# A change to a kernel

A Trainium2 kernel in Tile for eight cores. Each change is traced through the code before it is run; then its result is given, and at the end why.

## The inputs

From the reference program:

~~~python
D_MODEL = 1024
BATCH = 1
SEQ = 4096
DEPTH = 1
CHUNK = 64
MIX_WIDTH = D_MODEL
POOL_WIDTH = MIX_WIDTH // 2
ATTN_WIDTH = MIX_WIDTH - POOL_WIDTH
POOL_WINDOWS = (2, 4, 8, 16)
N_POOL_GROUPS = len(POOL_WINDOWS)
POOL_GROUP_DIM = POOL_WIDTH // N_POOL_GROUPS
HEAD_DIM = 64
N_HEADS = ATTN_WIDTH // HEAD_DIM
LEFT_CHUNKS = 8
BAND = (LEFT_CHUNKS + 1) * CHUNK
MAX_REL = 64
N_REL = 2 * MAX_REL + 1
IN_PROJ_WIDTH = 2 * POOL_WIDTH + 4 * ATTN_WIDTH
EPS = 1e-6
MASK_VALUE = -1e30
kernel_name = "hybrid_pool_chunkattn_block"
_drawn_inputs = setup_float32
def setup_float32(seed: int = 0) -> dict:
    key = jax.random.key(0)
    ks = jax.random.split(key, 9)
    x = jax.random.normal(ks[0], (BATCH, SEQ, D_MODEL), jnp.float32)
    norm_gain = 1.0 + 0.02 * jax.random.normal(ks[1], (DEPTH, D_MODEL), jnp.float32)
    w_in = jax.random.normal(ks[2], (DEPTH, D_MODEL, IN_PROJ_WIDTH), jnp.float32) * D_MODEL ** -0.5
    pool_w = jax.random.normal(ks[3], (DEPTH, N_POOL_GROUPS, POOL_GROUP_DIM, POOL_GROUP_DIM), jnp.float32) * POOL_GROUP_DIM ** -0.5
    pool_scale = 1.0 + 0.02 * jax.random.normal(ks[4], (DEPTH, POOL_WIDTH), jnp.float32)
    rel_bias = 0.5 * jax.random.normal(ks[5], (DEPTH, N_HEADS, N_REL), jnp.float32)
    w_out = jax.random.normal(ks[6], (DEPTH, MIX_WIDTH, D_MODEL), jnp.float32) * MIX_WIDTH ** -0.5
    final_norm_gain = 1.0 + 0.02 * jax.random.normal(ks[7], (D_MODEL,), jnp.float32)
    return {"x": x, "norm_gain": norm_gain, "w_in": w_in, "pool_w": pool_w,
            "pool_scale": pool_scale, "rel_bias": rel_bias, "w_out": w_out,
            "final_norm_gain": final_norm_gain}
def setup_float32(seed=0):
    import zlib
    import numpy as np
    out = dict(_drawn_inputs(seed))
    spreads = {}
    factors = {'norm_gain': 5.269, 'pool_scale': 8.0, 'rel_bias': 4.543, 'final_norm_gain': 2.862}
    for name, (base, spread) in spreads.items():
        noise = np.random.default_rng([zlib.crc32(name.encode()), seed]).standard_normal(out[name].shape)
        drawn = base * np.exp(spread * noise) if base else spread * noise
        out[name] = __import__('jax').numpy.asarray(drawn.astype(out[name].dtype))
    for name, factor in factors.items():
        out[name] = (out[name] * factor).astype(out[name].dtype)
    return out
def setup_inputs():
    return {k: jnp.asarray(v).astype(jnp.bfloat16) for k, v in setup_float32(0).items()}
~~~

## The kernel

This version passes the check below.

~~~python
from contextlib import ExitStack
import numpy as np
from concourse import bass, mybir
from concourse.libnrt import (
    PhysicalAddress,
    get_dma_mask_from_physical,
    logical_to_physical_core_id,
)
from concourse.masks import make_identity
BF = mybir.dt.bfloat16
F32 = mybir.dt.float32
ACTF = mybir.ActivationFunctionType
ALU = mybir.AluOpType
AX = mybir.AxisListType
ENG = mybir.EngineType
NEG = -1e30
def input_shard_spec():
    return {"x": (None, ("core_a", "core_b", "hbm"), None)}
def _peer(arm, r):
    lg = arm.logical - arm.logical % 8 + r
    phys = logical_to_physical_core_id(lg, arm.node_id_4)
    pa = PhysicalAddress.from_phys(phys, node_id=arm.node_id_4)
    return pa, get_dma_mask_from_physical(arm.pa.phys, phys)
def _engines(arm, src, dst):
    lg = arm.logical - arm.logical % 8
    a = logical_to_physical_core_id(lg + src, arm.node_id_4)
    b = logical_to_physical_core_id(lg + dst, arm.node_id_4)
    return bin(get_dma_mask_from_physical(a, b)).count("1")
def _tables():
    mask = np.zeros((8, 8, 2, 16), np.float32)
    for core in range(8):
        for c in range(8):
            loc = 8 + c
            for kc in range(16):
                ok = loc - 8 <= kc <= loc and (core > 0 or kc >= 8)
                far = kc <= loc - 2 - (c % 2)
                mask[core, c, 0, kc] = 0.0 if ok else NEG
                mask[core, c, 1, kc] = 1.0 if ok and far else 0.0
    onehot = np.zeros((8, 4, 8, 64), np.float32)
    for c in range(8):
        onehot[c, :, c] = 1.0
    onehot = onehot.astype(mybir.dt.np(BF)).reshape(8, 4, 512)
    cnt = np.zeros((8, 65), np.float32)
    for core in range(8):
        for g in range(4):
            w = 2 << g
            for t in range(16):
                cnt[core, g * 16 + t] = 1.0 / (min(w, t + 1) if core == 0 else w)
        cnt[core, 64] = 0.0 if core == 0 else 1.0
    return mask, onehot, cnt
def kernel(tc, ins, outs):
    nc = tc.nc
    x, w_in, w_out = ins["x"], ins["w_in"], ins["w_out"]
    out = outs[0]
    pid = nc.sync.partition_id()
    mask_np, onehot_np, cnt_np = _tables()
    mask_d = nc.inline_tensor(mask_np, name="mask_tab")
    onehot_d = nc.inline_tensor(onehot_np, name="onehot_tab")
    cnt_d = nc.inline_tensor(cnt_np, name="cnt_tab")
    e_d = nc.dram_tensor("bias_ext", [8, 320], BF)
    with (
        tc.sbuf_pool(name="const", bufs=1) as cp,
        tc.sbuf_pool(name="wts", bufs=3) as wp,
        tc.sbuf_pool(name="work", bufs=2) as sp,
        tc.psum_pool(name="ps", bufs=1) as pp,
        ExitStack() as ctx,
    ):
        ctx.enter_context(
            tc.manual_schedule(engines={ENG.PE, ENG.Activation, ENG.DVE, ENG.Pool, ENG.SP})
        )
        def ct(shape, dt, name):
            return cp.tile(shape, dt, name=name)
        xt = [ct([128, 1024], BF, f"xt{t}") for t in range(4)]
        gain = ct([128, 1024], BF, "gain")
        def load_x(t):
            nc.sync.dma_start(out=xt[t][:], in_=x[0, t * 128 : (t + 1) * 128, :])
        wsec = {}
        def load_w(name, c0, parts=1):
            w = wp.tile([128, 8, 512], BF, name=f"w_{name}", tag="w")
            src = w_in[0, :, c0 : c0 + 512].rearrange("(k p) c -> p k c", p=128)
            n = 8 // parts
            for i in range(parts):
                nc.sync.dma_start(out=w[:, i * n : (i + 1) * n, :], in_=src[:, i * n : (i + 1) * n, :])
            wsec[name] = w
        mk = ct([128, 2, 16], F32, "mk")
        cnt = ct([128, 65], F32, "cnt")
        b0 = ct([128, 8], BF, "b0")
        rb = ct([8, 129], BF, "rb")
        pw = ct([128, 4, 128], BF, "pw")
        psc = ct([128, 4], BF, "psc")
        wo = ct([128, 8, 1024], BF, "wo")
        gf = ct([128, 1024], BF, "gf")
        R = ct([128, 8, 192], BF, "R")
        Kh = ct([128, 2, 4, 512], BF, "Kh")
        Ko = ct([128, 2, 4, 512], BF, "Ko")
        Qz = ct([128, 2, 4, 512], BF, "Qz")
        Vh = ct([128, 4, 8, 65], BF, "Vh")
        Vo = ct([128, 4, 8, 65], BF, "Vo")
        pvx = ct([128, 4, 528], BF, "pvx")
        pvs = ct([128, 4, 16], BF, "pvs")
        pvh = ct([128, 4, 16], BF, "pvh")
        xT = ct([128, 8, 512], BF, "xT")
        yT = ct([128, 8, 512], BF, "yT")
        sg = ct([128, 8, 512], BF, "sg")
        rtile = [ct([128, 7, 1024], BF, f"recv{t}") for t in range(4)]
        halves = ((0, 64), (1, 0))
        load_x(0)
        nc.sync.dma_start(out=gain[:], in_=ins["norm_gain"][0].partition_broadcast(128))
        load_x(1)
        load_w("v", 2048, 2)
        load_x(2)
        load_x(3)
        for r0 in (0, 64):
            nc.sync.dma_start(out=mk[r0 : r0 + 8], in_=mask_d[bass.ds(pid, 1)].rearrange("a r m k -> (a r) m k"))
        nc.sync.dma_start(out=b0[:], in_=ins["rel_bias"][0, :, 0].partition_broadcast(128))
        load_w("k", 1536)
        nc.sync.dma_start(out=rb[:], in_=ins["rel_bias"][0])
        load_w("pv", 0)
        ident = ct([128, 128], BF, "ident")
        make_identity(nc, ident[:])
        mhalf = ct([128, 1], F32, "mhalf")
        nc.gpsimd.memset(mhalf[:], -0.5)
        for par, r0 in halves:
            nc.vector.memset(Kh[r0 : r0 + 64, par], 0.0)
        def rstd(ss):
            ms = sp.tile([128, 1], F32, name="ms", tag="ms", bufs=4)
            nc.gpsimd.tensor_scalar(
                out=ms[:], in0=ss, scalar1=1.0 / 1024, scalar2=1e-6, op0=ALU.mult, op1=ALU.add
            )
            rs = sp.tile([128, 1], F32, name="rs", tag="rs", bufs=4)
            nc.gpsimd.tensor_tensor(out=rs[:], in0=ms[:], in1=mhalf[:], op=ALU.pow)
            return rs
        xns = {}
        sss = {}
        def square(t):
            sq = sp.tile([128, 1024], BF, name="sq", tag="sq", bufs=1)
            ss = sp.tile([128, 1], F32, name="ss", tag="ss", bufs=4)
            nc.scalar.activation(out=sq[:], in_=xt[t][:], func=ACTF.Square, accum_out=ss[:])
            sss[t] = ss
        def normalize(t):
            rs = rstd(sss[t][:])
            xn = sp.tile([128, 1024], BF, name="xn", tag="xn", bufs=2)
            for c in (slice(0, 512), slice(512, 1024)):
                nc.vector.scalar_tensor_tensor(
                    out=xn[:, c], in0=xt[t][:, c], scalar=rs[:], in1=gain[:, c], op0=ALU.mult, op1=ALU.mult
                )
            xns[t] = xn
        def flip(t):
            for hf in range(2):
                tp = pp.tile([128, 4, 128], BF, name="tp", tag="S", bufs=2)
                for k in range(4):
                    kk = hf * 4 + k
                    nc.tensor.transpose(tp[:, k, :], xns[t][:, kk * 128 : (kk + 1) * 128], ident[:])
                nc.scalar.copy(xT[:, hf * 4 : hf * 4 + 4, t * 128 : (t + 1) * 128], tp[:])
        def values(t):
            ps = pp.tile([128, 512], F32, name="pj", tag="pj", bufs=2)
            for k in range(8):
                if k == 4 and t < 3:
                    flip(t + 1)
                nc.tensor.matmul(
                    ps[:], xT[:, k, t * 128 : (t + 1) * 128], wsec["v"][:, k, :],
                    start=(k == 0), stop=(k == 7),
                )
            nc.vector.tensor_copy(Vo[:, t, :, 0:64], ps[:].rearrange("p (h d) -> p h d", d=64))
        square(0)
        normalize(0)
        square(1)
        normalize(1)
        flip(0)
        square(2)
        normalize(2)
        square(3)
        values(0)
        normalize(3)
        for t in range(1, 4):
            values(t)
        nc.vector.memset(Vo[:, :, :, 64:65], 2.0)
        nc.sync.dma_start(out=cnt[:], in_=cnt_d[bass.ds(pid, 1), :].rearrange("a n -> (a n)").partition_broadcast(128))
        nc.sync.dma_start(out=pw[:], in_=ins["pool_w"][0].rearrange("g c d -> c g d"))
        nc.sync.dma_start(out=psc[:], in_=ins["pool_scale"][0].rearrange("(g d) -> d g", d=128))
        load_w("q", 1024)
        nc.sync.dma_start(out=wo[:], in_=w_out[0].rearrange("(k p) c -> p k c", p=128))
        nc.sync.dma_start(out=gf[:], in_=ins["final_norm_gain"][:].partition_broadcast(128))
        ext = ct([8, 320], BF, "ext")
        psh = ct([128, 4], F32, "psh")
        aux = ct([128, 4, 16], F32, "aux")
        def clear(buf):
            return [lambda par=par, r0=r0: nc.vector.memset(buf[r0 : r0 + 64, par], 0.0) for par, r0 in halves]
        def bias_rows():
            nc.vector.tensor_copy(ext[:, 0:127], rb[:, 0:1].to_broadcast([8, 127]))
            nc.vector.tensor_copy(ext[:, 127:256], rb[:])
            nc.vector.tensor_copy(ext[:, 256:320], rb[:, 128:129].to_broadcast([8, 64]))
            nc.vector.tensor_scalar(out=psh[:], in0=psc[:], scalar1=0.5, scalar2=None, op0=ALU.mult)
            for par, r0 in halves:
                a = slice(r0, r0 + 8)
                bb = b0[a, :].rearrange("p (j two) -> p j two", two=2)[:, :, par : par + 1].to_broadcast([8, 4, 16])
                nc.vector.tensor_tensor(
                    out=aux[a], in0=mk[a, 1:2, :].to_broadcast([8, 4, 16]), in1=bb, op=ALU.mult
                )
                nc.vector.tensor_tensor(
                    out=aux[a], in0=aux[a], in1=mk[a, 0:1, :].to_broadcast([8, 4, 16]), op=ALU.add
                )
        def spread(buf, k0, eng):
            def one(par, r0):
                a = slice(r0, r0 + 8)
                eng(
                    buf[a, par].rearrange("p j (c s) -> p j c s", s=64),
                    aux[a, :, k0 : k0 + 8].unsqueeze(3).to_broadcast([8, 4, 8, 64]),
                )
            return [lambda par=par, r0=r0: one(par, r0) for par, r0 in halves]
        def bias_tables():
            for par, r0 in halves:
                nc.sync.dma_start(out=Qz[r0 : r0 + 8, par], in_=onehot_d[:, :, :])
            nc.sync.dma_start(out=e_d[:, :], in_=ext[:])
            e_ap = e_d[:, :]
            nc.sync.dma_start(
                out=R[:], in_=bass.AP(e_ap.tensor, e_ap.offset, [[1, 128], [320, 8], [1, 192]])
            )
            load_w("ag", 2560)
        kh_rows = spread(Kh, 0, nc.vector.tensor_copy)
        ko_rows = spread(Ko, 8, nc.vector.tensor_copy)
        chores = clear(Ko) + clear(Qz)
        chores += [lambda: (bias_rows(), bias_tables(), ko_rows[0]()), ko_rows[1]] + kh_rows
        anti = ct([128, 128], BF, "anti")
        nc.gpsimd.memset(anti[:], 0.0)
        nc.gpsimd.affine_select(
            out=anti[:], in_=anti[:], compare_op=ALU.not_equal, fill=1.0,
            base=-127, pattern=[[1, 128]], channel_multiplier=1,
        )
        halo = [Vh[:], Kh[0:64, 0], Kh[64:128, 1], pvh[:]]
        with tc.collective(
            replica_groups=[list(range(8))],
            shared_outs=halo + [r[:] for r in rtile],
            sems=7,
        ) as cc:
            def send_next(moves, sem, wait):
                for arm in tc.SwitchCoreId([ENG.Pool], n=128):
                    me = arm.logical % 8
                    pa, m = _peer(arm, (me + 1) % 8)
                    kw = dict(remote_sem=sem, pid=pa.pnc, routing_id=pa.rid, dma_engine_mask=m)
                    for dst, src in moves:
                        cc.remote_dma(dst, src, **kw)
                    if wait:
                        n = _engines(arm, (me + 7) % 8, me)
                        cc.wait_inc(sem, wait[0] * n, acquire=wait[1])
            def proj(name, m, evac):
                box = []
                def part(i):
                    if i == 0:
                        box.append(pp.tile([128, 512], F32, name="pj", tag="pj", bufs=2))
                    ps = box[0]
                    for k in range(4 * i, 4 * i + 4):
                        nc.tensor.matmul(
                            ps[:], wsec[name][:, k, m * 128 : (m + 1) * 128], xT[:, k, :],
                            start=(k == 0), stop=(k == 7),
                        )
                    if i == 1:
                        evac(ps)
                return [lambda: part(0), lambda: part(1)]
            def run(parts):
                for p in parts:
                    p()
            def put_k(j):
                def f(ps):
                    nc.scalar.copy(Ko[0:64, 0, j, :], ps[0:64, :])
                    nc.vector.tensor_copy(Ko[64:128, 1, j, :], ps[64:128, :])
                return f
            send_next([(Vh[:], Vo[:])], cc.sems[4], None)
            for j in range(4):
                run(proj("k", j, put_k(j)))
                chores.pop(0)()
            def put_pv(g):
                def f(ps):
                    nc.scalar.copy(pvx[:, g, 16:528], ps[:])
                return f
            send_next(
                [(Kh[0:64, 0], Ko[0:64, 0]), (Kh[64:128, 1], Ko[64:128, 1])], cc.sems[4], (3, halo[0:3])
            )
            for g in range(4):
                run(proj("pv", g, put_pv(g)))
                if chores:
                    chores.pop(0)()
            nc.vector.tensor_copy(pvs[:], pvx[:, :, 512:528])
            send_next([(pvh[:], pvs[:])], cc.sems[5], (1, [pvh[:]]))
            load_w("pg", 512)
            def put_q(j):
                def f(ps):
                    nc.scalar.mul(Qz[0:64, 0, j, :], ps[0:64, :], 0.125)
                    nc.vector.tensor_scalar(
                        out=Qz[64:128, 1, j, :], in0=ps[64:128, :], scalar1=0.125, scalar2=None, op0=ALU.mult
                    )
                return f
            for j in range(3):
                run(proj("q", j, put_q(j)))
            now = [0]
            pre, post = {}, {}
            def later(d, n, f):
                d.setdefault(now[0] + n, []).append(f)
            def put_gate(slot):
                def f(ps):
                    th = sp.tile([128, 512], F32, name="th", tag="th")
                    def mul():
                        nc.vector.scalar_tensor_tensor(
                            out=sg[:, slot, :], in0=th[:], scalar=1.0, in1=ps[:], op0=ALU.add, op1=ALU.mult
                        )
                        if slot < 4:
                            nc.vector.tensor_tensor(
                                out=yT[:, slot, :], in0=yT[:, slot, :], in1=sg[:, slot, :], op=ALU.mult
                            )
                    later(pre, 1, lambda: nc.scalar.activation(out=th[:], in_=ps[:], func=ACTF.Tanh, scale=0.5))
                    later(post, 1, mul)
                return f
            def put_q_later(j):
                return lambda ps: later(pre, 1, lambda: put_q(j)(ps))
            tiles, probs, avs, flips = {}, {}, {}, {}
            def tok(t):
                return slice(t * 128, (t + 1) * 128)
            def scores(i):
                t, h = i // 8, i % 8
                j, par = h // 2, h % 2
                nh = 512 - 128 * t
                S = pp.tile([128, 2, 512], F32, name="S", tag="S", bufs=2)
                for bank, b_lo, b_hi in ((0, 0, 320), (1, 320, 640)):
                    for lo, hi, buf, off in ((0, nh, Kh, 128 * t), (nh, 640, Ko, -nh)):
                        s, e = max(lo, b_lo), min(hi, b_hi)
                        if s < e:
                            nc.tensor.matmul(
                                S[:, bank, s - b_lo : e - b_lo], Qz[:, par, j, tok(t)], buf[:, par, j, s + off : e + off],
                                start=(s == b_lo), stop=(bank == 0 and e == b_hi),
                            )
                nc.tensor.matmul(S[:, 1, 128:320], anti[:], R[:, h, :], start=False, stop=True)
                nm = sp.tile([128, 1], F32, name="nm", tag="nm", bufs=4)
                nc.vector.tensor_reduce(out=nm[:], in_=S[:, :, 0:320], axis=AX.XY, op=ALU.max, negate=True)
                tiles[i] = (S, nm)
            def expo(i):
                S, nm = tiles.pop(i)
                pb = sp.tile([128, 2, 320], BF, name="pb", tag="pb", bufs=3)
                nc.scalar.activation(out=pb[:], in_=S[:, :, 0:320], func=ACTF.Exp, bias=nm[:])
                probs[i] = pb
            def turn(i):
                pf = probs.pop(i)[:].rearrange("p a b -> p (a b)")
                pt = pp.tile([128, 7, 128], BF, name="pt", tag="pt")
                for kk in range(5):
                    nc.tensor.transpose(pt[:, kk, :], pf[:, kk * 128 : (kk + 1) * 128], ident[:])
                pts = sp.tile([128, 5, 128], BF, name="pts", tag="pts", bufs=3)
                if i % 4 != 3:
                    nc.scalar.copy(pts[:], pt[:, 0:5, :])
                else:
                    nc.vector.tensor_copy(pts[:], pt[:, 0:5, :])
                flips[i] = pts
                settle(pt)
            def apply(i):
                t, h = i // 8, i % 8
                half, hh = h // 4, h % 4
                if hh == 0:
                    avs[0] = pp.tile([128, 4, 65], F32, name="av", tag="av")
                av, pts = avs[0], flips.pop(i)
                for kk in range(5):
                    V = Vh[:, t + kk, h, :] if t + kk < 4 else Vo[:, t + kk - 4, h, :]
                    nc.tensor.matmul(av[:, hh, :], pts[:, kk, :], V, start=(kk == 0), stop=(kk == 4))
                if hh == 3:
                    rec = sp.tile([128, 4], F32, name="rec", tag="rec", bufs=2)
                    nc.vector.reciprocal(rec[:], av[:, :, 64])
                    y = sp.tile([128, 4, 64], BF, name="y", tag="y")
                    nc.vector.tensor_tensor(
                        out=y[:], in0=av[:, :, 0:64], in1=rec[:].unsqueeze(2).to_broadcast([128, 4, 64]), op=ALU.mult
                    )
                    avs["y"] = (t, half, y)
            def settle(pt):
                if "y" not in avs:
                    return
                t, half, y = avs.pop("y")
                yp = pt[:, 5:7, :]
                for q in range(2):
                    nc.tensor.transpose(
                        yp[:, q, :], y[:, 2 * q : 2 * q + 2, :].rearrange("p a b -> p (a b)"), ident[:]
                    )
                r = slice(4 + 2 * half, 6 + 2 * half)
                if t == 0:
                    nc.vector.tensor_copy(yT[:, r, tok(t)], yp)
                else:
                    nc.vector.tensor_tensor(out=yT[:, r, tok(t)], in0=yp, in1=sg[:, r, tok(t)], op=ALU.mult)
            def gate_first():
                nc.vector.tensor_tensor(
                    out=yT[:, 4:8, tok(0)], in0=yT[:, 4:8, tok(0)], in1=sg[:, 4:8, tok(0)], op=ALU.mult
                )
            wins = []
            def pool_sums():
                nc.gpsimd.tensor_scalar(
                    out=pvx[:, :, 0:16], in0=pvh[:], scalar1=cnt[:, 64:65], scalar2=None, op0=ALU.mult
                )
                for g in range(4):
                    cur, n0 = pvx[:, g, :], 0
                    for step in range(g + 1):
                        sh = 1 << step
                        if step == g:
                            nxt = sp.tile([128, 528], BF, name="win", tag="win", bufs=4)
                        else:
                            nxt = sp.tile([128, 528], F32, name=f"s{step % 2}", tag=f"s{step % 2}", bufs=1)
                        nc.gpsimd.tensor_tensor(
                            out=nxt[:, n0 + sh : 528], in0=cur[:, n0 + sh : 528], in1=cur[:, n0 : 528 - sh], op=ALU.add
                        )
                        cur, n0 = nxt[:], n0 + sh
                    wins.append(cur)
            def pool_diff(g):
                cur = wins[g]
                fx = sp.tile([128, 16], F32, name="fx", tag="fx")
                nc.vector.tensor_tensor(
                    out=fx[:], in0=cur[:, 16:32], in1=cnt[:, g * 16 : g * 16 + 16], op=ALU.mult
                )
                nc.vector.scalar_tensor_tensor(
                    out=cur[:, 32:528], in0=cur[:, 32:528], scalar=1.0 / (2 << g), in1=pvx[:, g, 32:528],
                    op0=ALU.mult, op1=ALU.subtract,
                )
                nc.vector.tensor_tensor(
                    out=cur[:, 16:32], in0=fx[:], in1=pvx[:, g, 16:32], op=ALU.subtract
                )
            def pool_mix(g):
                ps = pp.tile([128, 512], F32, name="pj", tag="pj", bufs=2)
                nc.tensor.matmul(ps[:], pw[:, g, :], wins[g][:, 16:528], start=True, stop=True)
                later(post, 0, lambda: nc.vector.tensor_scalar(
                    out=yT[:, g, :], in0=ps[:], scalar1=psh[:, g : g + 1], scalar2=None, op0=ALU.mult
                ))
            def outproj(t):
                last = t == 3
                box = {}
                def mm(n, ks, first, final):
                    if first:
                        if n == 0:
                            box["xr"] = sp.tile([128, 1024], F32, name="xr", tag="xr", bufs=1)
                            box["ss"] = sp.tile([128, 2], F32, name="ss2", tag="ss2", bufs=2)
                        box[n] = pp.tile([128, 512], F32, name="pj", tag="pj", bufs=2)
                    for k in ks:
                        nc.tensor.matmul(
                            box[n][:], yT[:, k, tok(t)], wo[:, k, n * 512 : (n + 1) * 512],
                            start=(first and k == ks[0]), stop=(final and k == ks[-1]),
                        )
                def add(n):
                    c = slice(n * 512, (n + 1) * 512)
                    xr = box["xr"]
                    nc.vector.tensor_tensor(out=xr[:, c], in0=box[n][:], in1=xt[t][:, c], op=ALU.add)
                def residual(n):
                    nc.tensor.matmul(
                        box[n][:], ident[:], xt[t][:, n * 512 : (n + 1) * 512], start=False, stop=False
                    )
                def src(n):
                    return box[n][:] if last else box["xr"][:, n * 512 : (n + 1) * 512]
                def sumsq(n):
                    c = slice(n * 512, (n + 1) * 512)
                    sq = sp.tile([128, 1024], BF, name="sq", tag="sq", bufs=1)
                    nc.scalar.activation(
                        out=sq[:, c], in_=src(n), func=ACTF.Square, scale=1.0 / 32,
                        accum_out=box["ss"][:, n : n + 1],
                    )
                def gains(n):
                    c = slice(n * 512, (n + 1) * 512)
                    eng = nc.vector if last else nc.gpsimd
                    eng.tensor_tensor(out=box["xr"][:, c], in0=src(n), in1=gf[:, c], op=ALU.mult)
                def finish():
                    xr, ss = box["xr"], box["ss"]
                    ms = sp.tile([128, 1], F32, name="ms", tag="ms", bufs=4)
                    nc.gpsimd.tensor_scalar(
                        out=ms[:], in0=ss[:, 0:1], scalar1=ss[:, 1:2], scalar2=1e-6, op0=ALU.add, op1=ALU.add
                    )
                    rs = sp.tile([128, 1], F32, name="rs", tag="rs", bufs=4)
                    nc.gpsimd.tensor_tensor(out=rs[:], in0=ms[:], in1=mhalf[:], op=ALU.pow)
                    ot = sp.tile([128, 1024], BF, name="ot", tag="xn", bufs=2)
                    rows = out[0].rearrange("(r t p) d -> t p r d", t=4, p=128)[t]
                    cuts = ((0, 512, t), (512, 1024, 6)) if last else ((0, 1024, t),)
                    for c0, c1, _ in cuts:
                        nc.vector.tensor_scalar(
                            out=ot[:, c0:c1], in0=xr[:, c0:c1], scalar1=rs[:], scalar2=None, op0=ALU.mult
                        )
                    for c0, c1, sem in cuts:
                        for arm in tc.SwitchCoreId([ENG.Pool, ENG.SP], n=128):
                            me = arm.logical % 8
                            if me != 0:
                                pa, m = _peer(arm, 0)
                                cc.remote_dma(
                                    rtile[t][:, me - 1, c0:c1], ot[:, c0:c1], remote_sem=cc.sems[sem],
                                    pid=pa.pnc, routing_id=pa.rid, dma_engine_mask=m,
                                )
                            else:
                                nc.sync.dma_start(out=rows[:, 0, c0:c1], in_=ot[:, c0:c1])
                                n = sum(_engines(arm, r, 0) for r in range(1, 8))
                                cc.wait_inc(cc.sems[sem], n, acquire=[rtile[t][:, :, c0:c1]])
                                nc.sync.dma_start(out=rows[:, 1:, c0:c1], in_=rtile[t][:, :, c0:c1])
                return mm, add, residual, sumsq, gains, finish
            def out_parts(t):
                mm, add, residual, sumsq, gains, finish = outproj(t)
                lo, hi = range(0, 4), range(4, 8)
                def end(n):
                    mm(n, lo, False, True)
                    later(pre, 1, lambda: add(n))
                    later(post, 1, lambda: sumsq(n))
                    later(pre, 2, lambda: gains(n))
                    if n == 1:
                        later(post, 2, finish)
                return [
                    lambda: mm(0, hi, True, False), lambda: end(0), lambda: mm(1, hi, True, False), lambda: end(1)
                ]
            pool_sums()
            fill = []
            for j in range(3, 4):
                fill += proj("q", j, put_q_later(j))
            for j in range(4):
                fill += proj("ag", j, put_gate(4 + j))
            for j in range(4):
                fill += proj("pg", j, put_gate(j))
            for t in range(3):
                fill += out_parts(t)
            for g in range(4):
                pre.setdefault(10 + 2 * g, []).append(lambda g=g: pool_diff(g))
            post.setdefault(11, []).append(gate_first)
            mm, add, residual, sumsq, gains, finish = outproj(3)
            for n in range(2):
                fill.append(lambda n=n: (mm(n, range(0, 4), True, False), residual(n)))
            assert len(fill) == 32
            def todo(d, i):
                for f in d.pop(i, []):
                    f()
            for i in range(32):
                now[0] = i
                todo(pre, i)
                scores(i)
                if i > 0:
                    turn(i - 1)
                expo(i)
                if 11 <= i < 19 and i % 2:
                    pool_mix((i - 11) // 2)
                fill[i]()
                if i > 0:
                    apply(i - 1)
                todo(post, i)
            turn(31)
            mm(0, range(4, 6), False, False)
            mm(1, range(4, 6), False, False)
            apply(31)
            settle(pp.tile([128, 7, 128], BF, name="pt", tag="pt"))
            for n in range(2):
                mm(n, range(6, 8), False, True)
                sumsq(n)
                gains(n)
            finish()
            assert not pre and not post
~~~

## The check

Each version is built for the chip and then run in the instruction-level simulator with its race detector on. The run must end, and the outputs must be finite and agree with the reference within bounds. A version can fail by a data race, a semaphore race, a deadlock, NaN or inf, wrong values, a read of memory that it has not written, or a refusal by the build. The simulator fills memory that was never written with NaN and refuses most reads of bytes that still belong to an earlier tile. Tile gives a tile its slot at its first write; tiles of one tag take their slots in the order in which the code first writes them, while other ready work may be reordered; a deadlock over slots is found when the kernel is built.

## Change 1, to the kernel above

~~~diff
--- before.py
+++ after.py
@@ -45,7 +45,7 @@
         for g in range(4):
             w = 2 << g
             for t in range(16):
-                cnt[core, g * 16 + t] = 1.0 / (min(w, t + 1) if core == 0 else w)
+                cnt[core, g * 16 + t] = w / min(w, t + 1) if core == 0 else 1.0
         cnt[core, 64] = 0.0 if core == 0 else 1.0
     return mask, onehot, cnt
 def kernel(tc, ins, outs):
@@ -71,7 +71,7 @@
         def ct(shape, dt, name):
             return cp.tile(shape, dt, name=name)
         xt = [ct([128, 1024], BF, f"xt{t}") for t in range(4)]
-        gain = ct([128, 1024], BF, "gain")
+        gain = sp.tile([128, 1024], BF, name="gain", tag="gain", bufs=1)
         def load_x(t):
             nc.sync.dma_start(out=xt[t][:], in_=x[0, t * 128 : (t + 1) * 128, :])
         wsec = {}
@@ -89,7 +89,6 @@
         pw = ct([128, 4, 128], BF, "pw")
         psc = ct([128, 4], BF, "psc")
         wo = ct([128, 8, 1024], BF, "wo")
-        gf = ct([128, 1024], BF, "gf")
         R = ct([128, 8, 192], BF, "R")
         Kh = ct([128, 2, 4, 512], BF, "Kh")
         Ko = ct([128, 2, 4, 512], BF, "Ko")
@@ -133,9 +132,10 @@
         xns = {}
         sss = {}
         def square(t):
-            sq = sp.tile([128, 1024], BF, name="sq", tag="sq", bufs=1)
             ss = sp.tile([128, 1], F32, name="ss", tag="ss", bufs=4)
-            nc.scalar.activation(out=sq[:], in_=xt[t][:], func=ACTF.Square, accum_out=ss[:])
+            nc.scalar.activation(
+                out=yT[:, 0:2, :].rearrange("p a b -> p (a b)"), in_=xt[t][:], func=ACTF.Square, accum_out=ss[:]
+            )
             sss[t] = ss
         def normalize(t):
             rs = rstd(sss[t][:])
@@ -180,6 +180,7 @@
         nc.sync.dma_start(out=psc[:], in_=ins["pool_scale"][0].rearrange("(g d) -> d g", d=128))
         load_w("q", 1024)
         nc.sync.dma_start(out=wo[:], in_=w_out[0].rearrange("(k p) c -> p k c", p=128))
+        gf = sp.tile([128, 1024], BF, name="gf", tag="gain", bufs=1)
         nc.sync.dma_start(out=gf[:], in_=ins["final_norm_gain"][:].partition_broadcast(128))
         ext = ct([8, 320], BF, "ext")
         psh = ct([128, 4], F32, "psh")
@@ -190,7 +191,10 @@
             nc.vector.tensor_copy(ext[:, 0:127], rb[:, 0:1].to_broadcast([8, 127]))
             nc.vector.tensor_copy(ext[:, 127:256], rb[:])
             nc.vector.tensor_copy(ext[:, 256:320], rb[:, 128:129].to_broadcast([8, 64]))
-            nc.vector.tensor_scalar(out=psh[:], in0=psc[:], scalar1=0.5, scalar2=None, op0=ALU.mult)
+            for g in range(4):
+                nc.vector.tensor_scalar(
+                    out=psh[:, g : g + 1], in0=psc[:, g : g + 1], scalar1=0.5 / (2 << g), scalar2=None, op0=ALU.mult
+                )
             for par, r0 in halves:
                 a = slice(r0, r0 + 8)
                 bb = b0[a, :].rearrange("p (j two) -> p j two", two=2)[:, :, par : par + 1].to_broadcast([8, 4, 16])
@@ -290,7 +294,7 @@
                         out=Qz[64:128, 1, j, :], in0=ps[64:128, :], scalar1=0.125, scalar2=None, op0=ALU.mult
                     )
                 return f
-            for j in range(3):
+            for j in range(2):
                 run(proj("q", j, put_q(j)))
             now = [0]
             pre, post = {}, {}
@@ -334,7 +338,7 @@
                 tiles[i] = (S, nm)
             def expo(i):
                 S, nm = tiles.pop(i)
-                pb = sp.tile([128, 2, 320], BF, name="pb", tag="pb", bufs=3)
+                pb = sp.tile([128, 2, 320], BF, name="pb", tag="pb", bufs=2)
                 nc.scalar.activation(out=pb[:], in_=S[:, :, 0:320], func=ACTF.Exp, bias=nm[:])
                 probs[i] = pb
             def turn(i):
@@ -342,13 +346,15 @@
                 pt = pp.tile([128, 7, 128], BF, name="pt", tag="pt")
                 for kk in range(5):
                     nc.tensor.transpose(pt[:, kk, :], pf[:, kk * 128 : (kk + 1) * 128], ident[:])
-                pts = sp.tile([128, 5, 128], BF, name="pts", tag="pts", bufs=3)
+                put = settle(pt) if i % 4 == 1 else None
+                pts = sp.tile([128, 5, 128], BF, name="pts", tag="pts", bufs=2)
                 if i % 4 != 3:
                     nc.scalar.copy(pts[:], pt[:, 0:5, :])
                 else:
                     nc.vector.tensor_copy(pts[:], pt[:, 0:5, :])
                 flips[i] = pts
-                settle(pt)
+                if put:
+                    put()
             def apply(i):
                 t, h = i // 8, i % 8
                 half, hh = h // 4, h % 4
@@ -368,7 +374,7 @@
                     avs["y"] = (t, half, y)
             def settle(pt):
                 if "y" not in avs:
-                    return
+                    return None
                 t, half, y = avs.pop("y")
                 yp = pt[:, 5:7, :]
                 for q in range(2):
@@ -377,9 +383,10 @@
                     )
                 r = slice(4 + 2 * half, 6 + 2 * half)
                 if t == 0:
-                    nc.vector.tensor_copy(yT[:, r, tok(t)], yp)
-                else:
-                    nc.vector.tensor_tensor(out=yT[:, r, tok(t)], in0=yp, in1=sg[:, r, tok(t)], op=ALU.mult)
+                    return lambda: nc.vector.tensor_copy(yT[:, r, tok(t)], yp)
+                return lambda: nc.vector.tensor_tensor(
+                    out=yT[:, r, tok(t)], in0=yp, in1=sg[:, r, tok(t)], op=ALU.mult
+                )
             def gate_first():
                 nc.vector.tensor_tensor(
                     out=yT[:, 4:8, tok(0)], in0=yT[:, 4:8, tok(0)], in1=sg[:, 4:8, tok(0)], op=ALU.mult
@@ -393,31 +400,26 @@
                     cur, n0 = pvx[:, g, :], 0
                     for step in range(g + 1):
                         sh = 1 << step
-                        if step == g:
-                            nxt = sp.tile([128, 528], BF, name="win", tag="win", bufs=4)
-                        else:
-                            nxt = sp.tile([128, 528], F32, name=f"s{step % 2}", tag=f"s{step % 2}", bufs=1)
+                        nxt = sp.tile([128, 528], F32, name=f"s{step % 2}", tag=f"s{step % 2}", bufs=1)
                         nc.gpsimd.tensor_tensor(
                             out=nxt[:, n0 + sh : 528], in0=cur[:, n0 + sh : 528], in1=cur[:, n0 : 528 - sh], op=ALU.add
                         )
                         cur, n0 = nxt[:], n0 + sh
-                    wins.append(cur)
-            def pool_diff(g):
-                cur = wins[g]
-                fx = sp.tile([128, 16], F32, name="fx", tag="fx")
-                nc.vector.tensor_tensor(
-                    out=fx[:], in0=cur[:, 16:32], in1=cnt[:, g * 16 : g * 16 + 16], op=ALU.mult
-                )
-                nc.vector.scalar_tensor_tensor(
-                    out=cur[:, 32:528], in0=cur[:, 32:528], scalar=1.0 / (2 << g), in1=pvx[:, g, 32:528],
-                    op0=ALU.mult, op1=ALU.subtract,
-                )
-                nc.vector.tensor_tensor(
-                    out=cur[:, 16:32], in0=fx[:], in1=pvx[:, g, 16:32], op=ALU.subtract
-                )
+                    nc.gpsimd.tensor_tensor(
+                        out=cur[:, 16:32], in0=cur[:, 16:32], in1=cnt[:, g * 16 : g * 16 + 16], op=ALU.mult
+                    )
+                    own = sp.tile([128, 528], F32, name="own", tag=f"s{1 - g % 2}", bufs=1)
+                    nc.gpsimd.tensor_scalar(
+                        out=own[:, 16:528], in0=pvx[:, g, 16:528], scalar1=float(2 << g), scalar2=None, op0=ALU.mult
+                    )
+                    d = sp.tile([128, 512], BF, name="d", tag="d", bufs=4)
+                    nc.gpsimd.tensor_tensor(
+                        out=d[:], in0=cur[:, 16:528], in1=own[:, 16:528], op=ALU.subtract
+                    )
+                    wins.append(d)
             def pool_mix(g):
                 ps = pp.tile([128, 512], F32, name="pj", tag="pj", bufs=2)
-                nc.tensor.matmul(ps[:], pw[:, g, :], wins[g][:, 16:528], start=True, stop=True)
+                nc.tensor.matmul(ps[:], pw[:, g, :], wins[g][:], start=True, stop=True)
                 later(post, 0, lambda: nc.vector.tensor_scalar(
                     out=yT[:, g, :], in0=ps[:], scalar1=psh[:, g : g + 1], scalar2=None, op0=ALU.mult
                 ))
@@ -427,7 +429,7 @@
                 def mm(n, ks, first, final):
                     if first:
                         if n == 0:
-                            box["xr"] = sp.tile([128, 1024], F32, name="xr", tag="xr", bufs=1)
+                            box["xr"] = sp.tile([128, 1024], F32, name="xr", tag="xr", bufs=2)
                             box["ss"] = sp.tile([128, 2], F32, name="ss2", tag="ss2", bufs=2)
                         box[n] = pp.tile([128, 512], F32, name="pj", tag="pj", bufs=2)
                     for k in ks:
@@ -447,23 +449,26 @@
                     return box[n][:] if last else box["xr"][:, n * 512 : (n + 1) * 512]
                 def sumsq(n):
                     c = slice(n * 512, (n + 1) * 512)
-                    sq = sp.tile([128, 1024], BF, name="sq", tag="sq", bufs=1)
+                    sq = sp.tile([128, 512], BF, name="sq", tag="sq", bufs=1)
                     nc.scalar.activation(
-                        out=sq[:, c], in_=src(n), func=ACTF.Square, scale=1.0 / 32,
+                        out=sq[:], in_=src(n), func=ACTF.Square, scale=1.0 / 32,
                         accum_out=box["ss"][:, n : n + 1],
                     )
                 def gains(n):
                     c = slice(n * 512, (n + 1) * 512)
-                    eng = nc.vector if last else nc.gpsimd
+                    eng = nc.vector if t > 1 else nc.gpsimd
                     eng.tensor_tensor(out=box["xr"][:, c], in0=src(n), in1=gf[:, c], op=ALU.mult)
-                def finish():
-                    xr, ss = box["xr"], box["ss"]
+                def scale():
+                    ss = box["ss"]
                     ms = sp.tile([128, 1], F32, name="ms", tag="ms", bufs=4)
                     nc.gpsimd.tensor_scalar(
                         out=ms[:], in0=ss[:, 0:1], scalar1=ss[:, 1:2], scalar2=1e-6, op0=ALU.add, op1=ALU.add
                     )
                     rs = sp.tile([128, 1], F32, name="rs", tag="rs", bufs=4)
                     nc.gpsimd.tensor_tensor(out=rs[:], in0=ms[:], in1=mhalf[:], op=ALU.pow)
+                    box["rs"] = rs
+                def finish():
+                    xr, rs = box["xr"], box["rs"]
                     ot = sp.tile([128, 1024], BF, name="ot", tag="xn", bufs=2)
                     rows = out[0].rearrange("(r t p) d -> t p r d", t=4, p=128)[t]
                     cuts = ((0, 512, t), (512, 1024, 6)) if last else ((0, 1024, t),)
@@ -485,9 +490,9 @@
                                 n = sum(_engines(arm, r, 0) for r in range(1, 8))
                                 cc.wait_inc(cc.sems[sem], n, acquire=[rtile[t][:, :, c0:c1]])
                                 nc.sync.dma_start(out=rows[:, 1:, c0:c1], in_=rtile[t][:, :, c0:c1])
-                return mm, add, residual, sumsq, gains, finish
+                return mm, add, residual, sumsq, gains, scale, finish
             def out_parts(t):
-                mm, add, residual, sumsq, gains, finish = outproj(t)
+                mm, add, residual, sumsq, gains, scale, finish = outproj(t)
                 lo, hi = range(0, 4), range(4, 8)
                 def end(n):
                     mm(n, lo, False, True)
@@ -495,7 +500,8 @@
                     later(post, 1, lambda: sumsq(n))
                     later(pre, 2, lambda: gains(n))
                     if n == 1:
-                        later(post, 2, finish)
+                        later(pre, 2, scale)
+                        later(post, 3 if t < 2 else 2, finish)
                 return [
                     lambda: mm(0, hi, True, False), lambda: end(0), lambda: mm(1, hi, True, False), lambda: end(1)
                 ]
@@ -509,23 +515,24 @@
                 fill += proj("pg", j, put_gate(j))
             for t in range(3):
                 fill += out_parts(t)
-            for g in range(4):
-                pre.setdefault(10 + 2 * g, []).append(lambda g=g: pool_diff(g))
             post.setdefault(11, []).append(gate_first)
-            mm, add, residual, sumsq, gains, finish = outproj(3)
+            mm, add, residual, sumsq, gains, scale, finish = outproj(3)
             for n in range(2):
                 fill.append(lambda n=n: (mm(n, range(0, 4), True, False), residual(n)))
             assert len(fill) == 32
             def todo(d, i):
                 for f in d.pop(i, []):
                     f()
+            scores(0)
+            expo(0)
+            run(proj("q", 2, put_q(2)))
             for i in range(32):
                 now[0] = i
                 todo(pre, i)
-                scores(i)
                 if i > 0:
+                    scores(i)
                     turn(i - 1)
-                expo(i)
+                    expo(i)
                 if 11 <= i < 19 and i % 2:
                     pool_mix((i - 11) // 2)
                 fill[i]()
@@ -536,10 +543,11 @@
             mm(0, range(4, 6), False, False)
             mm(1, range(4, 6), False, False)
             apply(31)
-            settle(pp.tile([128, 7, 128], BF, name="pt", tag="pt"))
+            settle(pp.tile([128, 7, 128], BF, name="pt", tag="pt"))()
             for n in range(2):
                 mm(n, range(6, 8), False, True)
                 sumsq(n)
                 gains(n)
+            scale()
             finish()
             assert not pre and not post
~~~

### Trace

1. Hunks in order.
- `_tables`: `cnt` becomes `w / min(w, t + 1)` on core 0 and 1.0 elsewhere.
- `gain` moves to `sp`, tag "gain", bufs=1. The const `gf` is removed and reappears under the same tag.
- `square` writes `yT[:, 0:2, :]` instead of an `sq` tile.
- `psh` takes 0.5/(2<<g) per column.
- The early q loop runs j=0,1. q2 moves after `scores(0)`, `expo(0)`.
- `pb` and `pts` go from 3 to 2 bufs.
- `settle` returns a closure and in `turn` is called only at i%4==1.
- `pool_sums` does all pooling on Pool with tags s0, s1, d. `pool_diff` is gone.
- `xr` gets bufs=2 and `sq` is [128,512]. `gains` runs on DVE for t>1. `finish` is split into `scale` and `finish`.

2. Pool arithmetic. Before: sum/w − x, with sum/min(w,t+1) for the first 16 tokens of core 0, then psc·0.5. Now: d = sum·cnt − w·x, and psh carries 0.5/w. For core 0, g=3, t=0: sum·16 − 16x, over 16, is sum − x. For other cores and for columns 32:528 the factor is 1. Column 64 of `cnt` is untouched. The algebra matches, and the window sum now stays F32 until d.

3. Are the s0/s1 slots (one each) safe?
- g=0: step 0 writes s0, `cur`=s0; `own` takes tag s1.
- g=1: s0, s1, `cur`=s1; `own` takes s0, whose step-0 tile was last read by step 1.
- g=2: s0, s1, s0, `cur`=s0; `own` takes s1, last read by step 2.
- g=3: s0, s1, s0, s1, `cur`=s1; `own` takes s0, last read by step 3.

Each earlier holder has its last reader ahead in Pool's program order, so no slot cycle arises. `cur` is written from n0 = 1, 3, 7, 15 upward and `own` from 16; each step reads from the n0 of the step before, and the product and the subtract begin at 16, so no unwritten byte is read. The in-place product touches `cur[:, 16:32]`, written by the last step.

4. Are the new Pool operands legal? All are SBUF: pvx (BF), cnt (F32), s tiles (F32), d (BF). No PSUM operand appears. The Trainium skill's GPSIMD page warns that consecutive Pool instructions are not a barrier between Q7 cores, but only where one reads partitions that a different core wrote; every operand here keeps its partitions. `cnt` comes from the earlier SP load and `pvh` from the `acquire` on sems[5].

5. `pool_mix(g)`: `wins[g][:]` is [128,512] BF, the same width as the old `16:528` slice. Four d tiles in four slots never rotate. Mixes run at i=11, 13, 15, 17 and evacuate in post of the same trip, ahead of the slot<4 product at post 12, 14, 16, 18. fill[19] reads rows 0:4 after that.

6. Can the shared "gain" slot deadlock or be read stale? `gf`'s DMA, its first write, needs the release of `gain`, last read by `normalize(3)` on DVE. On SP, `load_w("q")` sits ahead of it and already needs w_v free after `values(3)`, which follows `normalize(3)`. The loads that `normalize(3)` reads, xt3 and gain, are earlier on SP. No cycle; `gf` is read first in `gains`, far later.

7. `square` into `yT`: [128,2,512] merges to a contiguous [128,1024], BF as before. The junk is overwritten before any read: rows 0 and 1 by `pool_mix` at i=11 and 13. ACT writes and later DVE writes hit the same tile, so Tile tracks the WAW. Nothing is released there.

8. q2 and the peeled first trip. `scores(0)` uses j=0, par=0: written by the first q projection, `clear(Qz)`, the onehot DMA and the chores (eight, all popped by the end of the pv loop). q2 is evacuated before the loop; its first reader is `scores(4)`. q3 is fill 0 and 1, evacuated in pre 2, read at `scores(6)`. Loop trip 0 skips scores and turn; `tiles[0]` was consumed by the early `expo(0)`. Trip 1 does `scores(1)`, `turn(0)`, `expo(1)` as before. S alternates two slots. `pj` for q2 falls between q1 and q3, both evacuated ahead of reuse.

9. Two `pb`: `expo(2)` needs pb0, read by `turn(0)` in trip 1. At the end, `expo(31)` needs pb29, read by `turn(29)` in trip 30. Two `pts`: `turn(2)` writes the slot read by `apply(0)` in trip 1. Both releases come earlier in code order.

10. Does the delayed `settle` miss a reader? y appears in `apply(3)` at trip 4 and is settled in `turn(5)` at trip 6. `turn(1)` finds no y, gets None, and `if put` skips it.
- t=0 half 1: `apply(7)` trip 8, settled trip 10; `gate_first` is post 11.
- t=1 half 1: trip 16, settled trip 18; read at fill[22].
- t=2 half 1: `apply(23)` trip 24, settled in `turn(25)` of trip 26; read at fill[26], which follows the turn in the same trip. Tight, but in order.
- t=3 half 0: `apply(27)`, settled trip 30; read by the `range(4, 6)` matmuls after the loop.
- t=3 half 1: `apply(31)` leaves y, so the final `settle(...)()` calls a real closure.

The next y comes four trips later, always after the pop. sg rows 4:8 are complete by post 10, before t=1 multiplies at trip 14.

11. `pt` bank: seven transposes now precede the ACT copy of 0:5 and the DVE read of 5:7. The Trainium skill's PSUM page says two engines on one bank and quadrant collide, reads included; both accesses are to one tile, where Tile serialises same-bank pairs of engines. The same page says 2-byte transposes overwrite and never accumulate, so sharing the bank loses nothing. The next `pt` write follows both reads in code order.

12. Output schedule. t=0: fill 18..21; add(0) pre 20, sumsq(0) post 20, gains(0) pre 21, add(1) pre 22, sumsq(1) post 22, gains(1) then scale pre 23, finish post 24. t=1's xr is first written at pre 24, before t=0's finish at post 24: with one slot DVE would wait on itself, with two it takes the other. t=2's first write, pre 28, needs t=0's finish, post 24: earlier. t=3's first write comes after the loop and needs t=1's finish, post 28. t=2: end(1) at 29, scale pre 31, finish post 31; nothing exceeds 31, so the final assertion holds.

13. `scale` reads both `ss` columns after sumsq(1) and stores `box["rs"]`; rs and ms have four slots. For t=3, `scale()` follows both sumsq. ss2 has two slots: t=2's first write at post 28 needs t=0's scale at pre 23. `sq` is whole [128,512] and only ACT writes it.

14. Core 0's Pool blocks in `wait_inc` at finish(0), ahead of t=1's scale. The peers' sends for t=0 need nothing that core 0 does after the halo sent long before, so it clears. Semaphore indices and counts are unchanged.

15. Space: xr +4096, sq −1024, gf −2048, pb −1280, pts −1280, win to d −128, fx −128. The total shrinks by 1792 bytes per partition. PSUM tags are untouched.

16. No fault was found. The riskiest new access is t=2's rows 6:8 of `yT`, settled only in trip 26 and read there; `turn(i - 1)` standing before `fill[i]()` closes it. Next is xr across trip 24, closed by `bufs=2`. The forecast is that the version passes, the remaining doubt being in builder rules not visible here.

Verdict before the run: it passes the check (chance of passing: 92 in 100).

### Result

The version passed the check.

## Why change 1 passed

A near version deadlocked:

~~~text
concourse.bass_interp.DeadlockException: Deadlock detected!
Tile xr_1946 (needed by I-1991, InstTensorTensor from kernel.py::442) is waiting for a slot of tag 'xr' (without tag= or offset=, a tile's tag is its name) of pool 'work' (bufs=1); all of that tag's slots are held by xr_1823.
If the tiles on a line above must be live at the same time, raise bufs= for their tag or give some of them another tag.
Core 0, ins I-1998, InstTensorReduce from kernel.py::336 deadlocked waiting for instruction I-1991, InstTensorTensor from kernel.py::442 to start in instruction I-1998
[cut]
~~~

From that version to this one (the hunks that bear on the fault; 7 others are left out):

~~~diff
--- before.py
+++ after.py
@@ -429,5 +430,5 @@
                     if first:
                         if n == 0:
-                            box["xr"] = sp.tile([128, 1024], F32, name="xr", tag="xr", bufs=1)
+                            box["xr"] = sp.tile([128, 1024], F32, name="xr", tag="xr", bufs=2)
                             box["ss"] = sp.tile([128, 2], F32, name="ss2", tag="ss2", bufs=2)
                         box[n] = pp.tile([128, 512], F32, name="pj", tag="pj", bufs=2)
~~~

The change moves `finish` for t=0 and t=1 one trip later, `later(post, 3 if t < 2 else 2, finish)`. For t=0, `end(1)` is `fill[21]`, so `finish` runs at post 24. For t=1, `end(0)` is `fill[23]`, so `add(0)`, the first write of its `xr`, runs at pre 24. That write therefore precedes, in the code, the `tensor_scalar` that reads t=0's `xr` for the last time. Both are DVE work, under `manual_schedule`.

With one slot the write waits for a read behind it on its own engine. `bufs=2` on tag 'xr' gives t=1 the other slot. Later reuse is safe: t=2 first writes at pre 28, after post 24, and t=3 after the loop, after post 28.

The near version's message says this: xr_1946 waits for a slot of 'xr' (bufs=1) held by xr_1823, and InstTensorReduce I-1998 waits behind I-1991. Likely xr_1823 is t=0's tile, I-1991 is t=1's `add(0)`, and I-1998 is the reduce in `scores(24)`.

The original kernel also has `bufs=1`, but its `later(post, 2, finish)` put the last read at post 23, before pre 24. The rule that a slot is taken at first write comes from the stated check; that it is freed by its last reader fits the message.

The trace in hindsight. The forecast was right. Step 12 decided it: pre 24 against post 24, "with one slot DVE would wait on itself, with two it takes the other". The near run confirms that half.

Step 14 is false at "Core 0's Pool blocks in `wait_inc` at finish(0)": by default `wait_inc` executes nothing and holds no engine. Core 0's later accesses to the acquired `rtile[t]` wait, here the SP DMA that reads it. The conclusion stands without the block.

Step 16 ranked the `yT` read in trip 26 above `xr`, which the near run does not support. The other recounted figures hold, the 1792-byte saving included. The pass settles that the tiles fit, though not the exact sum, and it settles the builder-rule doubt; chip behaviour is not run.

To carry over. When a tile's last read is moved to a later trip, compare that trip and its place within it with the first write of the next tile of the same tag on the same engine, and count the slots this needs.
